# A change to a kernel

A Trainium2 kernel in raw Bass. Each change is traced through the code before it is run; then its result is given, and at the end why.

## The inputs

From the reference program:

~~~python
D_MODEL = 1024
BATCH = 1
SEQ = 256
DEPTH = 2
GRID_W = 64
RMS_EPS = 1e-6
NA_HEADS = 8
NA_HEAD_DIM = 64
NA_WIDTH = NA_HEADS * NA_HEAD_DIM
NA_KR = 8
NA_KC = 16
NA_QC = 16
NA_KCB = 2 * NA_QC
NA_NCB = GRID_W // NA_QC
FN_GROUPS = 8
FN_GROUP_DIM = 64
FN_WIDTH = FN_GROUPS * FN_GROUP_DIM
EVEN_IN = 3 * NA_WIDTH + FN_WIDTH
EVEN_MIX = NA_WIDTH + FN_WIDTH
ML_HEADS = 8
ML_QK_DIM = 64
ML_V_DIM = 128
ML_QK_WIDTH = ML_HEADS * ML_QK_DIM
ML_WIDTH = ML_HEADS * ML_V_DIM
ML_CHUNK = 64
ODD_IN = 2 * ML_QK_WIDTH + 2 * ML_WIDTH + 4 * ML_HEADS
MOE_GROUPS = 4
MOE_EXPERTS_PER_GROUP = 8
MOE_EXPERTS = MOE_GROUPS * MOE_EXPERTS_PER_GROUP
MOE_TOP_K = 2
MOE_FF = 512
MOE_BLOCK = 256
N_EVEN = (DEPTH + 1) // 2
N_ODD = DEPTH // 2
kernel_name = 'hybrid_natten_fnet_mlstm_hmoe_encoder'
_drawn_inputs = setup_inputs
def setup_inputs(seed: int = 0) -> dict:
    key = jax.random.key(seed)
    ks = jax.random.split(key, 21)
    nrm = lambda k, shape, scale: scale * jax.random.normal(k, shape, jnp.float32)
    gate_base = jnp.asarray([0.0, 3.0, 0.0, 3.0], jnp.float32)[None, :, None]
    od_gate_bias = (gate_base + nrm(ks[9], (N_ODD, 4, ML_HEADS), 0.1)).reshape(N_ODD, 4 * ML_HEADS)
    return {
        'x': nrm(ks[0], (BATCH, SEQ, D_MODEL), 1.0),
        'ev_norm': 1.0 + nrm(ks[1], (N_EVEN, D_MODEL), 0.05),
        'ev_w_in': nrm(ks[2], (N_EVEN, D_MODEL, EVEN_IN), D_MODEL ** -0.5),
        'ev_q_gain': 1.0 + nrm(ks[3], (N_EVEN, NA_HEAD_DIM), 0.05),
        'ev_k_gain': 1.0 + nrm(ks[4], (N_EVEN, NA_HEAD_DIM), 0.05),
        'ev_rel_bias': nrm(ks[5], (N_EVEN, NA_HEADS, 2 * NA_KR - 1, 2 * NA_KC - 1), 0.1),
        'ev_w_out': nrm(ks[6], (N_EVEN, EVEN_MIX, D_MODEL), EVEN_MIX ** -0.5),
        'od_norm': 1.0 + nrm(ks[7], (N_ODD, D_MODEL), 0.05),
        'od_w_in': nrm(ks[8], (N_ODD, D_MODEL, ODD_IN), D_MODEL ** -0.5),
        'od_gate_bias': od_gate_bias,
        'od_h_gain': 1.0 + nrm(ks[10], (N_ODD, ML_WIDTH), 0.05),
        'od_w_out': nrm(ks[11], (N_ODD, ML_WIDTH, D_MODEL), ML_WIDTH ** -0.5),
        'moe_norm': 1.0 + nrm(ks[12], (DEPTH, D_MODEL), 0.05),
        'moe_w_rg': nrm(ks[13], (DEPTH, D_MODEL, MOE_GROUPS), D_MODEL ** -0.5),
        'moe_b_rg': nrm(ks[14], (DEPTH, MOE_GROUPS), 0.01),
        'moe_w_re': nrm(ks[15], (DEPTH, D_MODEL, MOE_EXPERTS), D_MODEL ** -0.5),
        'moe_b_re': nrm(ks[16], (DEPTH, MOE_EXPERTS), 0.01),
        'moe_w_gate': nrm(ks[17], (DEPTH, MOE_EXPERTS, D_MODEL, MOE_FF), D_MODEL ** -0.5),
        'moe_w_up': nrm(ks[18], (DEPTH, MOE_EXPERTS, D_MODEL, MOE_FF), D_MODEL ** -0.5),
        'moe_w_down': nrm(ks[19], (DEPTH, MOE_EXPERTS, MOE_FF, D_MODEL), MOE_FF ** -0.5),
    }
def setup_inputs(seed=0):
    import zlib
    import numpy as np
    out = dict(_drawn_inputs(seed))
    spreads = {}
    factors = {}
    for name, (base, spread) in spreads.items():
        noise = np.random.default_rng([zlib.crc32(name.encode()), seed]).standard_normal(out[name].shape)
        drawn = base * np.exp(spread * noise) if base else spread * noise
        out[name] = jnp.asarray(drawn.astype(out[name].dtype))
    for name, factor in factors.items():
        out[name] = (out[name] * factor).astype(out[name].dtype)
    return out
~~~

## The kernel

This version passes the check below. Parts that the changes do not touch are left out, as marked.

~~~python
from contextlib import ExitStack
import numpy as np
import concourse.bass as bass
from concourse import mybir
P = 128
F32 = mybir.dt.float32
I32 = mybir.dt.int32
ALU = mybir.AluOpType
ACT = mybir.ActivationFunctionType
AX = mybir.AxisListType.X
ENG = mybir.EngineType
D = 1024
T = 256
TT = T // P
DC = D // P
EPS = 1e-6
GRID_W = 64
HEADS = 8
HP = HEADS // 2
NA_DH = 64
# ... lines 21 to 24 left out
ML_DV = 128
VE = ML_DV + 1
GROUPS, PER_GROUP, FF = 4, 8, 512
EXPERTS = GROUPS * PER_GROUP
ROUTE = GROUPS + EXPERTS
QUAD = 4
QUADS = EXPERTS // QUAD
CAP = P // QUAD
MAX_ROUNDS = T // CAP
DN_ROWS = FF // P
COLS = D // QUAD
SLOTS = 11
SLOT = 4096
# ... lines 38 to 44 left out
C_IDENT = 0
C_TRI = C_IDENT + P
# ... lines 47 to 58 left out
C_LAYER = max(C0_SIZE, C1_SIZE)
def shape_constants():
# ... lines 61 to 68 left out
    l0 = np.zeros((P, C_LAYER), np.float32)
# ... lines 70 to 85 left out
    l1 = np.zeros((P, C_LAYER), np.float32)
# ... lines 87 to 89 left out
    bw0 = np.where(tt[:, :P] <= s, 0.0, NEG)
    fw1 = np.where(tt[:, :P] >= s, 0.0, NEG)
    l1[:, C1_MASK:C1_SEL] = np.concatenate([fw0, bw1, bw0, fw1], axis=1)
    for h in range(HEADS):
# ... lines 94 to 100 stand in the diff
        def sb(name, width, dt=F32):
            return ctx.enter_context(nc.sbuf_tensor(name, [P, width], dt))
        def sem(name):
            return ctx.enter_context(nc.semaphore(name))
        mem = sb("mem", SLOTS * SLOT + AREA)
        x = sb("x", TT * D)
# ... lines 107 to 110 left out
        w_route = sb("w_route", 2 * DC * ROUTE)
        b_route = sb("b_route", 2 * ROUTE)
# ... lines 113 to 116 left out
        psum = ctx.enter_context(nc.psum_tensor("psum", [P, 8, 512], F32))
        def slot(n):
            return mem[:, PLACE[n] * SLOT:(PLACE[n] + 1) * SLOT]
        def carve(at, sizes):
            views, o = {}, 0
            for name, n in sizes:
                views[name] = at[:, o:o + n]
                o += n
            assert o <= at.shape[1], o
            return views
        area = mem[:, SLOTS * SLOT:SLOTS * SLOT + AREA]
        x3 = x[:, :].rearrange("p (t d) -> p t d", t=TT)
        x_in = slot(6)[:, 0:TT * D].rearrange("p (t d) -> p t d", t=TT)
# ... lines 130 to 132 left out
        def xnT_of(n):
            at = area if n % 2 else slot(4) if n == 0 else slot(3)
            return at[:, 0:DC * T].rearrange("p (c t) -> p c t", c=DC)
        ident = cst[:, C_IDENT:C_TRI]
# ... lines 137 to 141 left out
        def bank(b):
            return psum[:, b, :]
        def mbank(b):
            return psum[:, (b + 4) % 8, :]
        n_a = 4 + 2
        n_c = 6 + 2
# ... lines 148 to 154 stand in the diff
        for ph, n_loads in (("A", n_a), ("B", PIECES), ("C", n_c), ("D", PIECES)):
            for j in range(n_loads):
                if ph in RING and j // 3 == LOOP_AT:
                    continue
                n = DENSE[ph][j] if ph in DENSE else RING[ph][j % SLOTS]
                total[n] += 16
                arrived[ph, j] = (landed[n], total[n])
        def dense_slot(ph, j):
            return slot(DENSE[ph][j])
        def piece_slot(ph, n):
            return slot(RING[ph][n % SLOTS])
# ... lines 166 to 169 left out
                                  else (a["od_w_in"], a["od_w_out"], ORDER_C))
            w, b = (w_in, order[j]) if j < len(order) else (w_out, j - len(order))
            rows = "(p c) n -> p c n" if ph == "C" and j < len(order) else "(c p) n -> p c n"
            return w[0, :, b * 512:(b + 1) * 512].rearrange(rows, p=P)
# ... lines 174 to 179 stand in the diff
        s_gc = sem("gains_copied")
        s_x = sem("x_ready")
        s_xd = sem("x_dealt")
        s_ssq = sem("squares_summed")
# ... lines 184 to 199 left out
        s_qTp = {ph: sem(f"qkT_in_psum_{ph}") for ph in "AC"}
# ... lines 201 to 210 left out
        s_pT = sem("probsT_in_psum")
        s_pTc = sem("probsT_copied")
        s_pv = sem("pv_done")
        s_o = sem("attn_copied")
# ... lines 215 to 224 stand in the diff
        s_gp1 = sem("gate_exp1_ready")
        s_gln = sem("gate_log_ready")
        s_gtk = sem("gates_token_major")
        s_gTp = sem("gatesT_in_psum")
# ... lines 229 to 234 left out
        s_st = sem("st_done")
        s_bc = sem("m_broadcast")
        s_dl = sem("decay_log_ready")
        s_w = sem("decay_exp_ready")
        s_ws = sem("weighted_scores")
        s_nu = sem("num_done")
        s_rd = sem("inv_den_ready")
        s_hf = sem("h_fw_ready")
        s_hb = sem("h_ready")
# ... lines 244 to 247 left out
        s_hTp = sem("hT_in_psum")
        s_hTa = sem("hT_copied")
        A = {**carve(area, [("bias", BIAS_ROWS * HEADS * GRID_W), ("st", 160)]),
             **carve(slot(4), [("xnT", DC * T), ("sq", TT * D)]),
             **carve(slot(5), [("qkT", 8 * T), ("AB", 4 * 2 * T)]),
             **carve(slot(6), [("P", 4 * TT * T), ("PT", 4 * TT * T)]),
             **carve(slot(7), [("u", TT * 2048)]),
# ... lines 255 to 268 stand in the diff
             **carve(area[:, DC * T:DC * T + TT * D], [("L", TT * ROUTE), ("oh", 2 * TT * EXPERTS), ("mask", TT * EXPERTS),
                                                       ("G", TT * EXPERTS), ("rank", TT * EXPERTS), ("st", 64),
                                                       ("Ss", TT * P), ("Gs", TT * P), ("work", 512)])}
        SQ = {0: A["sq"], 1: area[:, DC * T:DC * T + TT * D], 2: C["og"], 3: area[:, DC * T:DC * T + TT * D]}
        u_a = A["u"].rearrange("p (t n) -> p t n", t=TT)
        qkT_a = A["qkT"].rearrange("p (c t) -> p c t", c=8)
# ... lines 275 to 277 left out
        mixT_a = A["mixT"].rearrange("p (c t) -> p c t", c=DC)
        AB = A["AB"].rearrange("p (c n) -> p c n", c=4)
        seqdft = A["lcst"][:, C0_SEQ:C0_CH].rearrange("p (t n) -> p t n", t=TT)
        chdft = A["lcst"][:, C0_CH:C0_MASK].rearrange("p (j n) -> p j n", j=2)
        namask = A["lcst"][:, C0_MASK:C0_SIZE]
        qk_c = C["qk"].rearrange("p (t n) -> p t n", t=TT)
        ve = C["ve"].rearrange("p (t h e) -> p t h e", t=TT, h=HEADS)
        og = C["og"].rearrange("p (t n) -> p t n", t=TT)
        qkT_c = C["qkT"].rearrange("p (c t) -> p c t", c=8)
        W_c = [C[f"W{h}"] for h in range(HEADS)]
        h_c = C["h"].rearrange("p (t n) -> p t n", t=TT)
        fw_c = C["fw"].rearrange("p (b t n) -> p b t n", b=2, t=TT)
        g4_c = C["g4"].rearrange("p (t j r n) -> p t j r n", t=TT, j=4, r=4)
        gtok = C["gtok"].rearrange("p (t n) -> p t n", t=TT)
        gw = C["gw"].rearrange("p (j t d h) -> p j t d h", j=3, t=TT, d=2)
        gT = C["gT"].rearrange("p (j t) -> p j t", j=4)
        F_c = C["F"].rearrange("p (d t) -> p d t", d=2)
        a_c = C["a"].rearrange("p (d t) -> p d t", d=2)
# ... lines 296 to 302 stand in the diff
        sel_c = C["lcst"][:, C1_SEL:C1_SIZE].rearrange("p (h n) -> p h n", h=HEADS)
        L3 = M["L"].rearrange("p (t n) -> p t n", t=TT)
        Ss_m = M["Ss"].rearrange("p (t e s) -> p t e s", t=TT, e=QUAD)
        Gs_m = M["Gs"].rearrange("p (t g s) -> p t g s", t=TT, g=QUAD)
        xT_m = M["xT"].rearrange("p (c s) -> p c s", c=DC)
        hT_m = M["hT"].rearrange("p (k s) -> p k s", k=DN_ROWS)
        h_m = M["h"].rearrange("p (n k) -> p k n", k=DN_ROWS)
        rk3 = M["rank"].rearrange("p (t e) -> p t e", t=TT)
        G3 = M["G"].rearrange("p (t e) -> p t e", t=TT)
# ... lines 312 to 322 left out
        def _(sp):
            sp.dma_start(ident, a["c_common"][:, C_IDENT:C_TRI]).then_inc(s_load["ident"], 16)
# ... lines 325 to 349 left out
            def last_and_more(ph, l):
                s = ms[l]
                n0 = 3 * LOOP_AT
                sp.wait_ge(used[ph], n0 + 3 - SLOTS)
                sp.wait_ge(s["rounds"], 1)
# ... lines 355 to 361 left out
            for n in range(PIECES):
                if n // 3 == LOOP_AT:
                    if n % 3 == 0:
                        last_and_more("B", 0)
                    continue
                if n < 4:
                    sp.wait_ge(used["A"], n + 1)
                elif n == 4:
                    sp.wait_ge(s_qms, 1)
                elif n == 5:
                    sp.wait_ge(s_sc, HP)
                    sp.wait_ge(s_f2, 4)
                elif n < 8:
                    sp.wait_ge(s_o, HP)
                elif n < 10:
                    sp.wait_ge(s_proj["A"], 2 if n == 8 else 4)
                elif n == 10:
                    sp.wait_ge(s_proj["A"], 4)
                else:
                    sp.wait_ge(used["B"], n - SLOTS + 1)
                expert_piece("B", 0, n)
            for j in range(n_c):
                if j < 6:
                    sp.wait_ge(used["B"], PIECES - SLOTS + 1 + j)
                elif j == 6:
                    sp.wait_ge(used["B"], PIECES)
                else:
                    sp.wait_ge(used["C"], 1)
                sp.dma_start(dense_slot("C", j).rearrange("p (c n) -> p c n", c=DC),
                             dense_source("C", j)).then_inc(arrived["C", j][0], 16)
            for n in range(PIECES):
                if n // 3 == LOOP_AT:
# ... lines 394 to 420 stand in the diff
            for g in (0, 2):
                sp.wait_ge(ms[1]["final_v"], g // 2 + 1)
                sp.dma_start(out[0].rearrange("(t p) d -> p t d", p=P)[:, :, g * COLS:(g + 1) * COLS],
# ... lines 424 to 426 left out
        def _(pool):
# ... lines 428 to 444 left out
            pool.tensor_tensor(every, every, namask.unsqueeze(1).broadcast_to([P, BIAS_ROWS * HEADS, GRID_W]),
                               ALU.add).then_inc(s_biasm, 1)
            route = w_route[:, :].rearrange("p (l c n) -> p l c n", l=2, c=DC)
            for l in range(2):
                pool.dma_start(route[:, l, :, 0:GROUPS],
                               a["moe_w_rg"][l].rearrange("(p c) n -> p c n", p=P)).then_inc(s_load["route"], 16)
                pool.dma_start(route[:, l, :, GROUPS:ROUTE],
                               a["moe_w_re"][l].rearrange("(p c) n -> p c n", p=P)).then_inc(s_load["route"], 16)
                pool.dma_start(b_route[:, l * ROUTE:l * ROUTE + GROUPS],
                               bcast(a["moe_b_rg"][l], GROUPS)).then_inc(s_load["route"], 16)
                pool.dma_start(b_route[:, l * ROUTE + GROUPS:(l + 1) * ROUTE],
                               bcast(a["moe_b_re"][l], EXPERTS)).then_inc(s_load["route"], 16)
# ... lines 457 to 464 left out
            pool.wait_ge(used["B"], PIECES)
            pool.dma_start(C["lcst"], a["c_layer1"]).then_inc(s_load["lc1"], 16)
        @block.scalar
        def _(act):
# ... lines 469 to 474 left out
            def norm(n):
# ... lines 476 to 478 left out
                for t in range(TT):
                    if n == 0:
                        act.wait_ge(s_load["x_low" if t else "x"], 16)
                    nc.scalar.activation(sq[:, t * D:(t + 1) * D], (x3 if n else x_in)[:, t], ACT.Square,
                                         accum_out=small[:, 8 + t:9 + t]).then_inc(s_ssq, 1)
                if n % 2:
                    act.wait_ge(s_load["gmoe"], 32)
                    for p in (2, 3):
                        act.wait_ge(s_xTp, 4 * n + p + 1)
                        for k in range(2):
                            c = 2 * p + k
                            nc.scalar.activation(xnT_of(n)[:, c, :], bank(p)[:, k * T:(k + 1) * T], ACT.Copy,
# ... lines 491 to 493 left out
                act.wait_ge(s_rs, n + 1)
            def inv_rms(t):
                return small[:, 14 + t:15 + t]
# ... lines 497 to 505 stand in the diff
                    for c in range(DC // 2):
                        nc.scalar.activation(xT_m[:, c], bank(6)[:, c * P:(c + 1) * P], ACT.Copy,
                                             scale=g_moe[l][:, c:c + 1]).then_inc(s["xT_a"], 1)
                def last_and_more():
                    act.wait_ge(s["rounds"], 1)
                    extra = act.value_load(extra_i[0:1, l:l + 1], min_val=0, max_val=EXPERTS * (MAX_ROUNDS - 1))
                    with act.Fori(0, extra + 1) as i:
# ... lines 513 to 517 left out
                        nc.scalar.activation(M["sg"], bank(4)[:, 0:P], ACT.Silu).then_inc(s["more_act"], 1)
                        nc.scalar.copy(M["GT"], bank(6)[:, 0:T]).then_inc(s["more_act"], 1)
                        act.wait_ge(s["more_pe"], i * 4 + 4)
                        nc.scalar.copy(M["y"], bank(5)[:, 0:COLS]).then_inc(s["more_act"], 1)
                for e in range(STATIC):
# ... lines 523 to 526 left out
                    act.wait_ge(used[ph], 3 * place(e) + 2)
                    nc.scalar.activation(M["sg"], bank(4)[:, 0:P], ACT.Silu).then_inc(s["silu"], 1)
                    act.wait_ge(s["gtp"], e + 1)
                    nc.scalar.copy(M["GT"], bank(6)[:, 0:T]).then_inc(s["gtc"], 1)
                    if e % QUAD == QUAD - 1 and e + 1 != LOOP_AT:
                        copy_chunks((e + 1) // QUAD)
                    act.wait_ge(used[ph], 3 * place(e) + 3)
                    nc.scalar.copy(M["y"], bank(5)[:, 0:COLS]).then_inc(s["y"], 1)
                act.wait_ge(s["done"], 1)
                for g in (1, 3):
                    total_g, x_g = acc_and_x(l, g)
                    nc.scalar.copy(x_g, total_g).then_inc(s["final_a"], 1)
# ... lines 539 to 543 left out
            for b in range(4):
                act.wait_ge(used["A"], b + 1)
                nc.scalar.activation(u_a[:, 0, b * 512:(b + 1) * 512], mbank(2 * b), ACT.Copy,
                                     scale=inv_rms(0)).then_inc(s_ua["A"], 1)
                if b == 0:
                    act.dma_start(A["lcst"], a["c_layer0"]).then_inc(s_load["lc0"], 16)
# ... lines 550 to 562 left out
            def copy_f1(c):
                act.wait_ge(s_f1, c + 1)
                nc.scalar.copy(AB[:, c], mbank(6 + c % 2)).then_inc(s_f1c, 1)
# ... lines 566 to 590 left out
            moe("B", 0)
            norm(2)
            def copy_u(j):
                act.wait_ge(used["C"], j + 1)
                b = ORDER_C[j]
                src = mbank(BANK_C[j])
                if b < 2:
                    nc.scalar.activation(qk_c[:, 0, b * 512:(b + 1) * 512], src, ACT.Copy,
                                         scale=inv_rms(0)).then_inc(s_ua["C"], 1)
                elif b < 4:
                    nc.scalar.activation(ve[:, 0, 4 * (b - 2):4 * (b - 1), 0:ML_DV],
                                         src.rearrange("p (h e) -> p h e", h=4), ACT.Copy,
                                         scale=inv_rms(0)).then_inc(s_ua["C"], 1)
                else:
                    for t in range(TT):
                        nc.scalar.activation(og[:, t, (b - 4) * 512:(b - 3) * 512],
                                             mbank(BANK_C[j] + t), ACT.Sigmoid, scale=inv_rms(t)).then_inc(s_og, 1)
            copy_u(0)
# ... lines 609 to 612 left out
            copy_u(1)
            def decay_exp(h):
                act.wait_ge(s_dl, h + 1)
# ... lines 616 to 618 left out
            copy_u(2)
            for h in range(HEADS):
                decay_exp(h)
            copy_u(3)
            copy_u(4)
            def forward(h):
                act.wait_ge(s_rd, h + 1)
                if h >= 2:
                    act.wait_ge(s_hb, 2 * (h - 1))
                for t in range(TT):
                    nc.scalar.activation(fw_c[:, h % 2, t], bank(0)[:, t * VE:t * VE + ML_DV], ACT.Copy,
                                         scale=C["st"][:, 4 * h + t:4 * h + t + 1]).then_inc(s_hf, 1)
# ... lines 631 to 638 stand in the diff
                nc.scalar.activation(h_stats(80, h), h_stats(80, h), ACT.Sqrt).then_inc(s_hrt, 1)
            def copy_hT(h):
                act.wait_ge(s_hTp, h + 1)
# ... lines 642 to 654 stand in the diff
                    copy_hT(h - 2)
            h_roots(HEADS - 1)
            copy_hT(HEADS - 2)
            copy_hT(HEADS - 1)
            moe("D", 1)
            for g in (1, 3):
                act.wait_ge(ms[1]["final_a"], g // 2 + 1)
# ... lines 662 to 665 left out
        def _(dve):
# ... lines 667 to 671 left out
            def link(ins):
                ins.then_inc(dvc, 1)
                join(1)
            def norm(n):
                def copy_bank(p):
                    dve.wait_ge(s_xTp, 4 * n + p + 1)
                    for k in range(2):
                        c = 2 * p + k
                        V.tensor_scalar(xnT_of(n)[:, c, :], bank(p)[:, k * T:(k + 1) * T], g_norm(n)[:, c:c + 1],
# ... lines 681 to 686 left out
                V.tensor_scalar(small[:, 10:12], small[:, 8:10], 1.0 / D, EPS, ALU.mult, ALU.add).then_inc(s_ms, 1)
# ... lines 688 to 693 left out
            def inv_rms(t):
                return small[:, 14 + t:15 + t]
            def out_proj(ph):
                q = 512 // DC
                for nb in range(2):
                    for t in range(TT):
                        dve.wait_ge(s_proj[ph], 2 * nb + t + 1)
                        dst = x3[:, t].rearrange("p (c q) -> p c q", c=DC)[:, :, nb * q:(nb + 1) * q]
                        V.tensor_tensor(dst, dst, bank(4 + 2 * nb + t).rearrange("p (q c) -> p c q", c=DC),
                                        ALU.add).then_inc(dvc, 1)
                join(4)
                dve.sem_inc(s_x, 1)
            def moe(ph, l):
                s = ms[l]
                st = M["st"]
# ... lines 709 to 717 stand in the diff
                gm = st[:, 8:10]
                link(V.reduce_max(gm, lg, AX))
                gmb = gm.unsqueeze(2).broadcast_to([P, TT, GROUPS])
                ge = st[:, 0:8].rearrange("p (t g) -> p t g", t=TT)
                V.tensor_tensor(ge, lg, gmb, ALU.subtract).then_inc(s["gsub"], 1)
                w = [M["work"][:, j * 64:(j + 1) * 64] for j in range(8)]
                w4 = [v.rearrange("p (t g e) -> p t g e", t=TT, g=GROUPS) for v in w]
                w3 = [v.rearrange("p (t e) -> p t e", t=TT) for v in w]
# ... lines 726 to 731 left out
                link(V.reduce_max(st[:, 10:12], g1, AX))
# ... lines 733 to 735 left out
                for t in range(TT):
                    le = L3[:, t, GROUPS:ROUTE].rearrange("p (g e) -> p g e", g=GROUPS)
                    V.tensor_tensor(w4[2][:, t], le, g2[:, t].unsqueeze(2).broadcast_to([P, GROUPS, PER_GROUP]),
                                    ALU.add).then_inc(dvc, 1)
                join(2)
                oh = [M["oh"][:, j * 64:(j + 1) * 64].rearrange("p (t e) -> p t e", t=TT) for j in range(2)]
                m3 = M["mask"].rearrange("p (t e) -> p t e", t=TT)
                def top(src, vmax):
                    link(V.reduce_max(vmax, src, AX))
                    for t in range(TT):
                        V.scalar_tensor_tensor(w3[4][:, t], src[:, t], vmax[:, t:t + 1], rankw,
                                               ALU.is_equal, ALU.mult).then_inc(dvc, 1)
                    join(2)
                    link(V.reduce_max(st[:, 12:14], w3[4], AX))
                def one_hot(j):
                    for t in range(TT):
                        V.tensor_scalar(oh[j][:, t], w3[4][:, t], st[:, 12 + t:13 + t], None,
                                        ALU.is_equal).then_inc(dvc, 1)
                top(w3[2], st[:, 16:18])
                one_hot(0)
                join(2)
                link(V.scalar_tensor_tensor(w3[5], oh[0], NEG, w3[2], ALU.mult, ALU.add))
                top(w3[5], st[:, 18:20])
                for t in range(TT):
                    V.scalar_tensor_tensor(m3[:, t], w3[4][:, t], st[:, 12 + t:13 + t], oh[0][:, t],
                                           ALU.is_equal, ALU.add).then_inc(s["mask"], 1)
                one_hot(1)
                V.tensor_tensor(st[:, 20:22], st[:, 18:20], st[:, 16:18], ALU.subtract).then_inc(s["esub"], 1)
# ... lines 764 to 771 stand in the diff
                            e = QUAD * q + k
                            if e == STATIC:
                                continue
                            ins = V.tensor_scalar(Ss_m[:, t, k], slotid[:, 0:CAP], rk3[:, t, e:e + 1], inv_rms(t),
                                                  ALU.is_equal, ALU.mult)
                            if e in (QUAD * q + QUAD - 1, STATIC - 1):
                                ins.then_inc(s["sel"], 1)
                def select_gates(e):
                    for t in range(TT):
                        V.tensor_scalar(Gs_m[:, t], slotid[:, 0:CAP].unsqueeze(1).broadcast_to([P, QUAD, CAP]),
                                        rk3[:, t, e:e + 1], G3[:, t, e:e + 1], ALU.is_equal, ALU.mult).then_inc(s["gsel"], 1)
                def copy_chunks(q):
                    dve.wait_ge(s["disp"], 2 * q + 1)
                    for c in range(DC // 2, DC):
# ... lines 786 to 794 stand in the diff
                link(V.tensor_tensor(st[:, 28:30], st[:, 26:28], st[:, 20:22], ALU.mult))
                V.tensor_tensor(w3[6], oh[0], st[:, 26:28].unsqueeze(2).broadcast_to([P, TT, EXPERTS]), ALU.mult).then_inc(dvc, 1)
                V.tensor_tensor(w3[7], oh[1], st[:, 28:30].unsqueeze(2).broadcast_to([P, TT, EXPERTS]), ALU.mult).then_inc(dvc, 1)
                join(2)
# ... lines 799 to 805 stand in the diff
                V.tensor_scalar(extra_i[:, l:l + 1], st[:, 31:32], float(EXPERTS), None, ALU.mult).then_inc(s["rounds"], 1)
                def gated(src, silu, n, done):
                    dve.wait_ge(silu, n)
                    link(V.tensor_tensor(M["h"], src, M["sg"], ALU.mult))
                    V.transpose(hT_m, h_m).then_inc(done, 1)
                def last_and_more():
                    dve.wait_ge(s["rounds"], 1)
                    extra = dve.value_load(extra_i[0:1, l:l + 1], min_val=0, max_val=EXPERTS * (MAX_ROUNDS - 1))
                    with dve.Fori(0, extra + 1) as i:
# ... lines 815 to 817 left out
                        for t in range(TT):
                            here = rk3[:, t, bass.ds(e, 1)].broadcast_to([P, CAP])
                            gate = G3[:, t, bass.ds(e, 1)].unsqueeze(2).broadcast_to([P, QUAD, CAP])
                            one = M["work"][:, t * CAP:(t + 1) * CAP]
                            V.tensor_tensor(one, here, slotid[:, bass.ds(first, CAP)], ALU.is_equal).then_inc(s["more_dve"], 1)
                            dve.wait_ge(s["more_dve"], i * 8 + (3 * t + 1))
                            V.tensor_scalar(Ss_m[:, t, 0], one, inv_rms(t), None, ALU.mult).then_inc(s["more_dve"], 1)
# ... lines 825 to 827 left out
                        V.tensor_tensor(M["h"], bank(4)[:, P:2 * P], M["sg"], ALU.mult).then_inc(s["more_dve"], 1)
# ... lines 829 to 858 left out
            for b in range(4):
                dve.wait_ge(used["A"], b + 1)
                V.tensor_scalar(u_a[:, 1, b * 512:(b + 1) * 512], mbank(2 * b + 1), inv_rms(1), None,
                                ALU.mult).then_inc(s_uv["A"], 1)
                if b == 1:
                    dve.wait_ge(s_qsq, 1)
                    link(V.reduce_sum(st[:, 32:64], A["sq"].rearrange("p (g d) -> p g d", d=NA_DH), AX))
                    V.tensor_scalar(st[:, 0:32], st[:, 32:64], 1.0 / NA_DH, EPS, ALU.mult, ALU.add).then_inc(s_qms, 1)
# ... lines 867 to 869 left out
                    for t in range(TT):
                        qk = u_a[:, t, 0:1024].rearrange("p (g d) -> p g d", d=NA_DH)
                        rs = st[:, 32 + 16 * t:48 + 16 * t].unsqueeze(2).broadcast_to([P, 16, NA_DH])
                        V.tensor_tensor(qk, qk, rs, ALU.mult).then_inc(s_qn, 1)
                    dve.wait_ge(s_load["qkgain"], 64)
                if b == 2:
                    for p in range(4):
                        dve.wait_ge(s_qTp["A"], p + 1)
# ... lines 878 to 886 left out
            def row_max(h):
# ... lines 888 to 890 left out
                for t in range(TT):
                    V.tensor_tensor(P_a[:, h % 4, t].rearrange("p (r k) -> p r k", k=GRID_W),
                                    mbank(h % 4)[:, t * T:(t + 1) * T].rearrange("p (r k) -> p r k", k=GRID_W),
                                    bias_a[:, 2 - 2 * t:6 - 2 * t, h, :], ALU.add).then_inc(dvc, 1)
# ... lines 895 to 935 left out
            def copy_u(j):
                dve.wait_ge(used["C"], j + 1)
                b = ORDER_C[j]
                src = mbank(BANK_C[j] + 1)
                if b < 2:
                    V.tensor_scalar(qk_c[:, 1, b * 512:(b + 1) * 512], src, inv_rms(1), None,
                                    ALU.mult).then_inc(s_uv["C"], 1)
                else:
                    V.tensor_scalar(ve[:, 1, 4 * (b - 2):4 * (b - 1), 0:ML_DV],
                                    src.rearrange("p (h e) -> p h e", h=4), inv_rms(1), None,
                                    ALU.mult).then_inc(s_uv["C"], 1)
# ... lines 947 to 949 left out
            for t in range(TT):
                V.scalar_tensor_tensor(gtok[:, t], mbank(7)[:, t * 32:(t + 1) * 32], inv_rms(t), b_gates[:, :],
                                       ALU.mult, ALU.add).then_inc(dvc, 1)
# ... lines 953 to 960 left out
            V.memset(ve[:, :, :, ML_DV:VE], 1.0).then_inc(s_gtk, 1)
            link(V.memset(C["g4"], 0.0))
            dve.wait_ge(s_gex, 1)
            V.tensor_scalar(gw[:, 1], gw[:, 1], 1.0, None, ALU.add).then_inc(s_gp1, 1)
# ... lines 965 to 980 left out
            for d in range(2):
                lf = gTi[:, d, 1, :] if d == 0 else gTi[:, d, 1, ::-1]
                V.tensor_tensor_scan(way(F_c, d), one8, lf, 0.0, ALU.mult, ALU.add).then_inc(dvc, 1)
# ... lines 984 to 994 left out
            def decay(h):
                dve.wait_ge(s_bc, h // 4 + 1)
                for o, d, stile, t0, n in SEG:
                    V.scalar_tensor_tensor(W_c[h][:, o:o + n], mbank(h % 4)[:, d * T + t0:d * T + t0 + n],
                                           aT[:, 0, d, stile, h:h + 1], mlmask[:, o:o + n], ALU.add, ALU.min).then_inc(dvc, 1)
                join(4)
                dve.sem_inc(s_dl, 1)
            def weigh(h):
                dve.wait_ge(s_w, h + 1)
                dve.wait_ge(s_st, h // 2 + 1)
# ... lines 1005 to 1010 left out
            def inv_den(h):
                dve.wait_ge(s_nu, h + 1)
# ... lines 1013 to 1018 left out
            def both_ways(h):
                dve.wait_ge(s_hf, 2 * (h + 1))
                for t in range(TT):
                    V.scalar_tensor_tensor(h_c[:, t, h * ML_DV:(h + 1) * ML_DV], bank(1)[:, t * VE:t * VE + ML_DV],
                                           st[:, 4 * h + 2 + t:4 * h + 3 + t], fw_c[:, h % 2, t], ALU.mult, ALU.add).then_inc(s_hb, 1)
            def h_mean_squares(h):
                dve.wait_ge(s_hsq, 2 * (h + 1))
                V.tensor_scalar(h_stats(80, h), h_stats(64, h), 1.0 / ML_DV, EPS, ALU.mult, ALU.add).then_inc(s_hms, 1)
            def h_normed(h):
                dve.wait_ge(s_hrt, h + 1)
                link(V.reciprocal(h_stats(64, h), h_stats(80, h)))
                for t in range(TT):
                    o = slice(h * ML_DV, (h + 1) * ML_DV)
                    V.scalar_tensor_tensor(h_c[:, t, o], h_c[:, t, o], st[:, 64 + 8 * t + h:65 + 8 * t + h],
                                           og[:, t, o], ALU.mult, ALU.mult).then_inc(s_hn, 1)
# ... lines 1034 to 1036 left out
            for p in range(4):
                dve.wait_ge(s_qTp["C"], p + 1)
# ... lines 1039 to 1043 left out
            for h in range(HEADS):
# ... lines 1045 to 1053 left out
                if h == 2:
                    copy_u(5)
# ... lines 1056 to 1058 left out
            moe("D", 1)
        @block.tensor
        def _(pe):
            def mm(out_, lhsT, rhs, start=True, stop=True):
                return nc.tensor.matmul(out_, lhsT, rhs, start=start, stop=stop)
            def two_chunks_T(to, p, src):
                for c in range(2):
                    for t in range(TT):
                        k = 2 * p + c
                        last = nc.tensor.transpose(to[:, (2 * c + t) * P:(2 * c + t + 1) * P],
                                                   src[:, t, k * P:(k + 1) * P], ident)
                return last
            def x_T(n):
                if n == 0:
                    for t in range(TT):
                        pe.wait_ge(s_load["x_low" if t else "x"], 16)
                        for c in range(DC):
                            o = (c % 2 * TT + t) * P
                            ins = nc.tensor.transpose(bank(c // 2)[:, o:o + P], x_in[:, t, c * P:(c + 1) * P], ident)
                            if t and c % 2:
                                ins.then_inc(s_xTp, 1)
# ... lines 1080 to 1083 left out
            def dense_block(ph, j, lhs, b0, chunk0=None, chunk_sem=s_xTv):
# ... lines 1085 to 1087 left out
                for t in range(TT):
                    for c in range(DC):
# ... lines 1090 to 1093 left out
                        last = mm(bank(b0 + t), lhs[:, c, t * P:(t + 1) * P], w[:, c, :], c == 0, c == DC - 1)
                last.then_inc(used[ph], 1)
            def moe(ph, l):
                s = ms[l]
                x_T(2 * l + 1)
                pe.wait_ge(s_load["route"], 128)
                route = w_route[:, :].rearrange("p (l c n) -> p l c n", l=2, c=DC)
                for c in range(DC):
                    if c < DC // 2:
# ... lines 1103 to 1111 stand in the diff
                for g in range(QUAD - 1):
                    x_to_sum(g)
# ... lines 1114 to 1120 stand in the diff
                mm(count, ones, m3[:, 0], True, False)
                mm(count, ones, m3[:, 1], False, True).then_inc(s["count"], 1)
                x_to_sum(QUAD - 1).then_inc(s["more_slots"], 1)
                def gather(out_, c, rhs):
                    for t in range(TT):
                        last = mm(out_, x3[:, t, c * P:(c + 1) * P], rhs[t], t == 0, t == TT - 1)
                    return last
                ORDER_R = (*range(DC // 2, DC), *range(DC // 2))
                def one_half(j, w_slot, k, ready=None):
                    for r in ORDER_R:
                        if ready is not None:
                            ready(r)
                        for g in range(QUAD):
                            last = mm(bank(4)[g * CAP:(g + 1) * CAP, j * P:(j + 1) * P], xT_m[:, r, k * CAP:(k + 1) * CAP],
                                      w_slot[:, r * FF + g * P:r * FF + (g + 1) * P], r == ORDER_R[0], r == ORDER_R[-1])
                    return last
                def gate_up(g_slot, u_slot, k, ready=None):
                    for r in ORDER_R:
                        if ready is not None:
                            ready(r)
                        for g in range(QUAD):
# ... lines 1142 to 1144 left out
                            last = mm(bank(4)[g * CAP:(g + 1) * CAP, 0:2 * P].rearrange("p (j n) -> p j n", j=2),
                                      xT_m[:, r, k * CAP:(k + 1) * CAP], both, r == ORDER_R[0], r == ORDER_R[-1])
                    return last
                def keep_going():
                    for _ in range(3):
                        mm(bank(7), ident, cst[:, 0:512])
                def down(d_slot, waits=()):
                    for r in range(DN_ROWS):
                        if waits and r % 2 == 0:
                            pe.wait_ge(*waits[r // 2])
                        for g in range(QUAD):
                            last = mm(bank(5)[g * CAP:(g + 1) * CAP, 0:COLS], hT_m[:, r, :],
                                      d_slot[:, r * D + g * COLS:r * D + (g + 1) * COLS], r == 0, r == DN_ROWS - 1)
                    return last
                def gates_T():
                    for t in range(TT):
                        last = nc.tensor.transpose(bank(6)[:, t * P:(t + 1) * P],
                                                   M["Gs"][:, t * P:(t + 1) * P], ident)
                    return last
                def combine(half_done=None):
                    for t in range(TT):
                        for g in range(QUAD):
                            last = nc.tensor.matmul(bank(g)[:, t * COLS:(t + 1) * COLS], M["GT"][g * CAP:(g + 1) * CAP, t * P:(t + 1) * P],
                                                    M["y"][g * CAP:(g + 1) * CAP, :], start=False, stop=True,
# ... lines 1169 to 1172 left out
                def gather_quad(q):
                    pe.wait_ge(s["sel"], 2 * (q + 1))
                    for half in (1, 0):
                        if half == 0 and q:
                            pe.wait_ge(s["gtc"], QUAD * q)
                        for c in range(4 * half, 4 * half + 4):
                            last = gather(bank(6 + half)[:, c % 4 * P:(c % 4 + 1) * P], c,
                                          [M["Ss"][:, t * P:(t + 1) * P] for t in range(TT)])
                        last.then_inc(s["disp"], 1)
                def last_and_more():
                    g_slot, u_slot, d_slot = (piece_slot(ph, 3 * LOOP_AT + kind) for kind in range(3))
                    pe.wait_ge(s["rounds"], 1)
# ... lines 1185 to 1198 left out
                for e in range(STATIC):
# ... lines 1200 to 1211 left out
                    if e in APART:
                        one_half(0, piece_slot(ph, n), k, chunk_ready if k == 0 else None).then_inc(used[ph], 1)
                    else:
                        pe.wait_ge(*arrived[ph, n + 1])
                        gate_up(piece_slot(ph, n), piece_slot(ph, n + 1), k,
                                chunk_ready if k == 0 else None).then_inc(used[ph], 5 if e == LOOP_AT else 2)
# ... lines 1218 to 1223 left out
                    if e in APART:
                        pe.wait_ge(*arrived[ph, n + 1])
                        one_half(1, piece_slot(ph, n + 1), k).then_inc(used[ph], 1)
# ... lines 1227 to 1231 left out
                    if e == STATIC - 1:
                        down(piece_slot(ph, n + 2), ((s_hd, 16 * (l + 1)), arrived[ph, n + 2])).then_inc(used[ph], 1)
                    else:
                        pe.wait_ge(*arrived[ph, n + 2])
                        down(piece_slot(ph, n + 2)).then_inc(used[ph], 1)
# ... lines 1237 to 1242 left out
            pe.wait_ge(s_load["ident"], 16)
            pe.wait_ge(s_load["gains"], 32)
            nc.tensor.transpose(mbank(3)[:, 0:G_ROWS], g_rows[0:G_ROWS, :], ident[0:G_ROWS, 0:G_ROWS]).then_inc(s_gr, 1)
# ... lines 1246 to 1252 left out
            for p in range(4):
                two_chunks_T(mbank(p), p, u_a).then_inc(s_qTp["A"], 1)
# ... lines 1255 to 1274 left out
            def channel_dft(c):
# ... lines 1276 to 1280 left out
                mm(mbank(7)[:, 0:T], chdft[:, 1, :], AB[:, c, T:2 * T], False, True).then_inc(s_f2, 1)
# ... lines 1282 to 1338 left out
            out_rows(0, 0, range(HP)).then_inc(s_proj["A"], 1)
            out_rows(0, 1, range(HP)).then_inc(s_proj["A"], 1)
            pe.wait_ge(*arrived["A", 5])
            for t in range(TT):
                out_rows(1, t, (*range(HP, DC), *range(HP))).then_inc(s_proj["A"], 1)
# ... lines 1344 to 1386 left out
            pe.wait_ge(s_dl, 4)
            m_on_all(1)
            part(3, 2, 1, range(DC)).then_inc(used["C"], 1)
            pe.wait_ge(s_dl, HEADS)
            for p in range(4):
                two_chunks_T(mbank(p), p, qk_c).then_inc(s_qTp["C"], 1)
# ... lines 1393 to 1395 left out
            def ml_scores(p):
# ... lines 1397 to 1403 left out
                last.then_inc(s_st, 1)
            def numerators(h):
# ... lines 1406 to 1409 left out
                else:
                    pe.wait_ge(s_hf, 2 * h)
                    pe.wait_ge(s_hb, 2 * h)
# ... lines 1413 to 1423 left out
                mm(bb[:, VE:2 * VE], w[:, T + P:2 * T], v[1]).then_inc(s_nu, 1)
            def head_T(h):
# ... lines 1426 to 1434 left out
                last.then_inc(s_hTp, 1)
            def project(h):
# ... lines 1437 to 1441 left out
                for nb in range(2):
                    w = dense_slot("C", 6 + nb).rearrange("p (c n) -> p c n", c=DC)
                    for t in range(TT):
                        last = mm(bank(4 + 2 * nb + t), mixT_c[:, h, t * P:(t + 1) * P], w[:, h, :], h == 0, h == HEADS - 1)
                        if h == HEADS - 1:
                            last.then_inc(s_proj["C"], 1)
# ... lines 1448 to 1459 left out
            part(5, 2, 1, range(4, DC)).then_inc(used["C"], 1)
# ... lines 1461 to 1493 left out
~~~

## The check

Each version is built for the chip and then run in the instruction-level simulator with its race detector on. The run must end, and the outputs must be finite and agree with the reference within bounds. A version can fail by a data race, a semaphore race, a deadlock, NaN or inf, wrong values, a read of memory that it has not written, or a refusal by the build. The simulator fills memory that was never written with NaN and refuses most reads of bytes that still belong to an earlier tile.

## Change 1, to the kernel above

~~~diff
--- before.py
+++ after.py
@@ -94,7 +94,7 @@
         l1[h % 4 * 32 + h, C1_SEL + h * P:C1_SEL + (h + 1) * P] = 1.0
     return common, l0, l1
 AREA = 4128
-PLACE = (0, 1, 2, 3, 4, 5, 8, 9, 6, 10, 7)
+PLACE = (0, 2, 4, 6, 8, 10, 9, 7, 5, 3, 1)
 def build(nc, a, out):
     ctx = ExitStack()
     with ctx:
@@ -148,7 +148,7 @@
         ORDER_C = (0, 1, 4, 5, 2, 3)
         BANK_C = (0, 2, 4, 6, 4, 6)
         DENSE = {"A": (0, 1, 2, 3, 8, 9), "C": (8, 9, 10, 0, 1, 2, 7, 8)}
-        RING = {"B": tuple(range(SLOTS)), "D": (0, 4, 1, 2, 3, 9, 6, 10, 5, 7, 8)}
+        RING = {"B": tuple(range(SLOTS)), "D": (0, 1, 2, 9, 10, 4, 6, 5, 7, 8, 3)}
         landed = [sem(f"landed_{n}") for n in range(SLOTS)]
         used = {ph: sem(f"used_{ph}") for ph in "ABCD"}
         total, arrived = [0] * SLOTS, {}
@@ -174,6 +174,8 @@
         s_load = {n: sem(f"loaded_{n}") for n in
                   ("x", "x_low", "ident", "cst", "lc0", "lc1", "bias", "qkgain", "gains", "gmoe", "route", "gates")}
         s_half = sem("landed_A_first_half")
+        s_route = sem("logit_parts_in_psum")
+        s_routec = sem("logit_parts_copied")
         s_hd = sem("half_of_last_down_landed")
         s_warm = sem("warm_tile_ready")
         s_gr = sem("gains_in_psum")
@@ -215,10 +217,11 @@
         s_proj = {ph: sem(f"projected_{ph}") for ph in "AC"}
         def moe_sems(l):
             return {n: sem(f"{n}_{l}") for n in
-                    ("logits", "gsub", "gexp", "esub", "eexp", "mask", "rank", "count", "rounds",
+                    ("mask", "rounds",
                      "sel", "gsel", "disp", "xT_a", "xT_v", "silu", "hT", "gtp", "gtc", "y", "done", "final_a", "final_v",
                      "more_slots", "more_done", "more_landed", "more_pe", "more_act", "more_dve")}
-        ms = [moe_sems(0), moe_sems(1)]
+        once_a_layer = {n: sem(n) for n in ("logits", "gsub", "gexp", "esub", "eexp", "rank", "count")}
+        ms = [{**moe_sems(l), **once_a_layer} for l in range(2)]
         s_gt = sem("gates_done")
         s_gab = sem("gate_abs_ready")
         s_gex = sem("gate_exp_ready")
@@ -255,14 +258,12 @@
              **carve(slot(10), [("mixT", DC * T), ("lcst", C_LAYER)])}
         C = {**carve(area, [("gtok", TT * 32), ("gw", 3 * TT * 16), ("gT", 4 * T), ("F", 2 * T), ("a", 2 * T),
                             ("nM", 2 * T), ("E", 2 * T), ("aT", 64), ("st", 160)]),
-             **carve(slot(9), [(f"W{h}", 3 * T) for h in range(HEADS // 2)]),
-             **carve(slot(10), [(f"W{h}", 3 * T) for h in range(HEADS // 2, HEADS)]),
-             **carve(slot(3), [("xnT", DC * T), ("qkT", 8 * T)]),
-             **carve(slot(4), [("qk", TT * 1024), ("lcst", C_LAYER)]),
-             **carve(slot(5), [("og", TT * D), ("h", TT * D)]),
-             **carve(slot(6), [("ve", TT * HEADS * VE), ("fw", 2 * TT * P)])}
-        C["mixT"] = area[:, TT * 32 + 3 * TT * 16:][:, 0:DC * T]
-        C["squares"] = area[:, TT * 32 + 3 * TT * 16 + DC * T:][:, 0:4 * TT * P]
+             **carve(slot(9), [(f"W{h}", 3 * T) for h in range(5)]),
+             **carve(slot(10), [(f"W{h}", 3 * T) for h in range(5, HEADS)]),
+             **carve(slot(3), [("xnT", DC * T), ("qk", TT * 1024)]),
+             **carve(slot(4), [("ve", TT * HEADS * VE), ("lcst", C_LAYER)]),
+             **carve(slot(5), [("og", TT * D), ("qkT", 8 * T)]),
+             **carve(slot(6), [("fw", 2 * TT * P), ("h", TT * D)])}
         C["g4"] = area[:, TT * 32 + 3 * TT * 16 + 4 * T:][:, 0:TT * 4 * P]
         M = {**carve(area[:, 0:DC * T], [("xT", DC * P), ("GT", TT * P), ("y", COLS), ("sg", P), ("h", P),
                                          ("hT", DN_ROWS * CAP)]),
@@ -296,7 +297,7 @@
         nM = C["nM"].rearrange("p (d t) -> p d t", d=2)
         E_c = C["E"].rearrange("p (d t) -> p d t", d=2)
         aT = C["aT"].rearrange("p (k d t h) -> p k d t h", k=2, d=2, t=TT)
-        mixT_c = C["mixT"].rearrange("p (c t) -> p c t", c=DC)
+        mixT_c = C["qk"].rearrange("p (c t) -> p c t", c=DC)
         def h_stats(o, h):
             return C["st"][:, o:o + 2 * HEADS].rearrange("p (t h) -> p t h", t=TT)[:, :, h]
         mlmask = C["lcst"][:, C1_MASK:C1_SEL]
@@ -394,27 +395,16 @@
                     if n % 3 == 0:
                         last_and_more("D", 1)
                     continue
-                if n == 0:
-                    sp.wait_ge(used["C"], 4)
-                elif n == 1:
-                    sp.wait_ge(s_qTp["C"], 4)
-                    sp.wait_ge(s_dl, HEADS)
-                elif n < 4:
-                    sp.wait_ge(used["C"], n + 3)
-                elif n == 4:
-                    sp.wait_ge(s_st, HEADS // 2)
-                elif n == 5:
-                    sp.wait_ge(s_nu, HEADS // 2)
+                if n < 3:
+                    sp.wait_ge(used["C"], n + 4)
+                elif n < 6:
+                    sp.wait_ge(s_nu, HEADS)
                 elif n == 6:
-                    sp.wait_ge(s_nu, HEADS)
-                    sp.wait_ge(s_hb, 2 * HEADS)
+                    sp.wait_ge(s_hTp, HEADS)
                 elif n == 7:
-                    sp.wait_ge(s_nu, HEADS)
-                elif n == 8:
                     sp.wait_ge(s_hn, 2 * HEADS)
-                    sp.wait_ge(s_hTp, HEADS)
                 elif n < 11:
-                    sp.wait_ge(s_proj["C"], 2 if n == 9 else 4)
+                    sp.wait_ge(s_proj["C"], 2 if n == 8 else 4)
                 else:
                     sp.wait_ge(used["D"], n - SLOTS + 1)
                 expert_piece("D", 1, n)
@@ -497,9 +487,13 @@
             def moe(ph, l):
                 s = ms[l]
                 norm(2 * l + 1)
-                act.wait_ge(s["gsub"], 1)
+                act.wait_ge(s_route, l + 1)
+                for o in (0, 64):
+                    ins = nc.scalar.copy(M["work"][o:o + ROUTE, 0:T], bank(4)[o:o + ROUTE, 0:T])
+                ins.then_inc(s_routec, 1)
+                act.wait_ge(s["gsub"], l + 1)
                 nc.scalar.activation(M["st"][:, 0:8], M["st"][:, 0:8], ACT.Exp).then_inc(s["gexp"], 1)
-                act.wait_ge(s["esub"], 1)
+                act.wait_ge(s["esub"], l + 1)
                 nc.scalar.activation(M["st"][:, 20:22], M["st"][:, 20:22], ACT.Exp).then_inc(s["eexp"], 1)
                 def copy_chunks(q):
                     act.wait_ge(s["disp"], 2 * q + 2)
@@ -631,8 +625,7 @@
             def h_squares(h):
                 act.wait_ge(s_hb, 2 * (h + 1))
                 for t in range(TT):
-                    o = (h % 4 * TT + t) * P
-                    nc.scalar.activation(C["squares"][:, o:o + P], h_c[:, t, h * ML_DV:(h + 1) * ML_DV],
+                    nc.scalar.activation(C["qk"][:, (2 * h + t) * P:(2 * h + t + 1) * P], h_c[:, t, h * ML_DV:(h + 1) * ML_DV],
                                          ACT.Square, accum_out=C["st"][:, 64 + 8 * t + h:65 + 8 * t + h]).then_inc(s_hsq, 1)
             def h_roots(h):
                 act.wait_ge(s_hms, h + 1)
@@ -642,13 +635,12 @@
                 nc.scalar.activation(mixT_c[:, h, :], bank(2 + h % 2)[:, 0:T], ACT.Copy,
                                      scale=g_cols[:, G_HEADS + h:G_HEADS + h + 1]).then_inc(s_hTa, 1)
             for h in range(HEADS):
-                if h == 3:
-                    copy_u(5)
                 forward(h)
                 if h:
                     h_roots(h - 1)
                 h_squares(h)
                 if h == 3:
+                    copy_u(5)
                     copy_hT(0)
                     copy_hT(1)
                 elif h > 3:
@@ -709,9 +701,9 @@
                 norm(2 * l + 1)
                 dve.wait_ge(s_load["route"], 128)
                 dve.wait_ge(s_load["cst"], 16)
-                dve.wait_ge(s["logits"], 1)
-                for t in range(TT):
-                    V.scalar_tensor_tensor(L3[:, t], bank(4 + t)[:, 0:ROUTE], inv_rms(t),
+                dve.wait_ge(s["logits"], l + 1)
+                for t in range(TT):
+                    V.scalar_tensor_tensor(L3[:, t], bank(4 + t)[:, T:T + ROUTE], inv_rms(t),
                                            b_route[:, l * ROUTE:(l + 1) * ROUTE], ALU.mult, ALU.add).then_inc(dvc, 1)
                 join(2)
                 lg = L3[:, :, 0:GROUPS]
@@ -764,8 +756,8 @@
                 join(2)
                 dve.wait_ge(s["mask"], 2)
                 link(V.tensor_scalar(w3[6], m3, 1e4, -1e4, ALU.mult, ALU.add))
-                dve.wait_ge(s["rank"], 1)
-                link(V.tensor_tensor(rk3, bank(4)[:, 288:352].rearrange("p (t e) -> p t e", t=TT), w3[6], ALU.add))
+                dve.wait_ge(s["rank"], l + 1)
+                link(V.tensor_tensor(rk3, bank(4)[:, 320:384].rearrange("p (t e) -> p t e", t=TT), w3[6], ALU.add))
                 def select(q):
                     for t in range(TT):
                         for k in range(QUAD):
@@ -786,9 +778,9 @@
                         V.tensor_scalar(xT_m[:, c], bank(7)[:, c % 4 * P:(c % 4 + 1) * P],
                                         g_moe[l][:, c:c + 1], None, ALU.mult).then_inc(s["xT_v"], 1)
                 select(0)
-                dve.wait_ge(s["gexp"], 1)
+                dve.wait_ge(s["gexp"], l + 1)
                 link(V.reduce_sum(st[:, 22:24], ge, AX))
-                dve.wait_ge(s["eexp"], 1)
+                dve.wait_ge(s["eexp"], l + 1)
                 link(V.tensor_scalar(st[:, 24:26], st[:, 20:22], 1.0, None, ALU.add))
                 link(V.tensor_tensor(st[:, 24:26], st[:, 24:26], st[:, 22:24], ALU.mult))
                 link(V.reciprocal(st[:, 26:28], st[:, 24:26]))
@@ -799,7 +791,7 @@
                 link(V.tensor_tensor(G3, w3[6], w3[7], ALU.add))
                 select_gates(0)
                 copy_chunks(0)
-                dve.wait_ge(s["count"], 1)
+                dve.wait_ge(s["count"], l + 1)
                 link(V.reduce_max(st[:, 30:31], bank(5)[:, 64:96], AX))
                 link(V.tensor_tensor(st[:, 32:40], thr, st[:, 30:31].broadcast_to([P, MAX_ROUNDS]), ALU.is_lt))
                 link(V.reduce_sum(st[:, 31:32], st[:, 32:40], AX))
@@ -1103,9 +1095,15 @@
                         pe.wait_ge(s_xTv, (l + 1) * DC + l * DC // 2 + c + 1)
                     else:
                         pe.wait_ge(s_xTa, l * DC // 2 + c - DC // 2 + 1)
-                    for t in range(TT):
-                        last = mm(bank(4 + t)[:, 0:ROUTE], xnT_of(1)[:, c, t * P:(t + 1) * P],
-                                  route[:, l, c, :], c == 0, c == DC - 1)
+                    o = c % 2 * 64
+                    last = mm(bank(4)[o:o + ROUTE, 0:T], route[:, l, c, :], xnT_of(1)[:, c, :], c < 2, c >= DC - 2)
+                last.then_inc(s_route, 1)
+                parts = M["work"][:, 0:T]
+                pe.wait_ge(s_routec, l + 1)
+                for t in range(TT):
+                    for o in (0, 64):
+                        last = mm(bank(4 + t)[:, T:T + ROUTE], parts[o:o + ROUTE, t * P:(t + 1) * P],
+                                  ident[o:o + ROUTE, o:o + ROUTE], o == 0, o == 64)
                 last.then_inc(s["logits"], 1)
                 def x_to_sum(g):
                     return mm(bank(g).rearrange("p (t q c) -> p t q c", t=TT, c=DC), ident, x_by_rows(g))
@@ -1114,7 +1112,7 @@
                 pe.wait_ge(s_load["cst"], 16)
                 pe.wait_ge(s["mask"], 2)
                 m3 = M["mask"].rearrange("p (t e) -> p t e", t=TT)
-                rank, count = bank(4)[:, 288:352], bank(5)[:, 64:96]
+                rank, count = bank(4)[:, 320:384], bank(5)[:, 64:96]
                 mm(rank[:, 0:32], tri, m3[:, 0])
                 mm(rank[:, 32:64], ones, m3[:, 0], True, False)
                 mm(rank[:, 32:64], tri, m3[:, 1], False, True).then_inc(s["rank"], 1)
~~~

### Trace

1. The diff in order.
- `PLACE`: a new map from slot number to place in `mem`.
- `RING["D"]`: becomes (0,1,2,9,10,4,6,5,7,8,3).
- New semaphores `s_route`, `s_routec`. Seven semaphores become shared by both layers (`once_a_layer`).
- `C` views: W0-4 in slot 9, W5-7 in slot 10, xnT+qk in 3, ve+lcst in 4, og+qkT in 5, fw+h in 6. `mixT_c` and the squares lie on `C["qk"]`.
- SP: new waits for phase D pieces 0..10.
- ACT: copies of bank 4 to `M["work"]`, waits with `l + 1`, squares address, `copy_u(5)` after `h_squares(3)`.
- DVE: logits read at `T:T+ROUTE`, rank at 320:384, waits with `l + 1`.
- PE: routing transposed on two column halves, then an identity matmul; rank at 320:384.

2. `PLACE` holds 0..10 once each, so no slots coincide. `gate_up` uses a `both` operand over two slots, whose lines are left out. The Trainium skill (SBUF) says a step of 32768 elements fails, which is 8 slots of 4096. Ring B neighbours have places 0,2,4,6,8,10,9,7,5,3,1: steps of at most 2. Ring D has places 0,2,4,3,1,8,9,10,7,5,6, then 0: the largest is 1 to 8, 7*4096 = 28672. That fits. Negative steps existed before (ring B slots 9 to 10 were places 10 to 7).

3. Carve sizes. Slot 9: 5*768 = 3840. Slot 10: 2304. Slot 3: 2048+2048 = 4096. Slot 5: 2048+2048 = 4096. Slot 6: 512+2048. Slot 4: ve 2*8*129 = 2064 plus `C_LAYER`. The mask holds 256+256+128+128 = 768 and the selectors 8*128 = 1024, so C1 is 1792. C0 appears to be 1024+256+64 = 1344. The sum 3856 is under 4096. The assert holds.

4. Are the phase C homes free when written? Dense C takes 8,9,10,0,1,2,7,8. Slots 3..6 are ring B slots, and `copy_u` waits on `used["C"]`, which PE raises after all of B. `lcst` waits `used["B"]` at PIECES. W4 moves from slot 10 (dense block 2) to slot 9 (block 1), released earlier than before. `SQ[2]` is still `og`, the low half of slot 5, and qkT is the high half.

5. Phase D waits.
- n=0,1,2 in slots 0,1,2: dense blocks 3,4,5, released at `used["C"]` 4,5,6. The wait is n+4.
- n=3,4,5 in slots 9,10,4: W, ve and lcst. `s_nu` 8 is after the last numerators. The mask was read before `s_dl` 8, which PE waited for.
- n=6 in slot 6: fw and h. `s_hTp` 8 follows the last head transpose. Square reads feed `s_hsq`, then DVE's chain to `s_hn`.
- n=7 in slot 5: og is last read by `h_normed`, `s_hn` 16. qkT was read before `s_st`, on which `weigh` waited.
- n=8 in slot 7: output block 0, `s_proj` 2. n=9 in slot 8: `s_proj` 4. n=10 in slot 3: mixT, `s_proj` 4.
Each wait covers every reader seen.

6. Do squares damage mixT? Square h writes qk columns 256h+128t; mixT row h is columns 256h..256h+255. Only the same head coincides, and `copy_hT(h)` waits `s_hTp`, which descends from the same head's `s_hsq`. For h=0, qk itself was read by the transposes that precede the numerators. Head 7 ends at column 2048. Closed.

7. `copy_u(5)` on ACT reads mbank(6) = bank 2 and writes ve heads 4..7 for t=0. `forward(3)` needs `s_rd` 4, hence numerators(3), which use only ve heads 0..3. `h_squares(3)` needs `s_hb` 8, which DVE gives after `forward(3)`. Neither needs the copy. Then `copy_hT(0)` follows it. Two risks: PE may wait for this copy before numerators(3) (deadlock), or may have relied on `s_hf` 8 to imply it (race). The PE waits near numerators(4) and in `head_T` are left out. Nothing printed shows either fault.

8. Transposed routing. `lhsT` is [128,36], `rhs` [128,256], output 36 partitions at o=0 or 64 of bank 4. c=0 and c=1 start, c=6 and c=7 stop. The Trainium skill (PSUM) says a start clears a bank over the quadrants written: quadrants 0,1 for o=0 and 2,3 for o=64. The two groups do not clear each other. ACT copies rows 0..35 and 64..99 after `s_route`; PE meanwhile waits on `s_routec`, so bank 4 has no second user. Only the second copy increments; ScalarE is a strict FIFO, and the kernel signals DVE groups by their last instruction likewise.

9. The second stage: bank(4+t), columns 256..291, K=36 from partitions 0 and 64, with `ident[o:o+36,o:o+36]`. It sums both halves and yields token-major logits. All operand rows were written, starts are aligned to 64, and the start and stop flags are correct. Do two row tiles then write one bank with only queue order? Yes: o=0 and o=64 lie in different 64-row groups, and the Trainium skill (PSUM) says concurrent writes from different row tiles to one bank × quadrant collide. `combine` gives each row group its own bank. Whether this pair counts as unordered depends on the tile mode and on whether the detector follows same-engine matmuls; the printed lines name no tile position. This stays open as a risk.

10. `M["work"]` lies at area columns 3016..3527, within `SQ` for odd norms, already written by the same engine before `s_rs`. DVE first uses `work` after `logits`, which PE raises after reading `parts`. The layer 1 overlay on E and aT is covered as `SQ[3]` already rewrote those columns. Rank 320..383 misses 256..291, and count 64..95 of bank 5 misses its logits.

11. Shared semaphores: each gets one increment per layer, and the printed waits use l+1. The layer 1 `gsub` increment follows layer 0's `gexp`, so it cannot meet the older wait; the same holds for esub/eexp, rank, count and logits. ACT's new `s_route` wait comes after its own xnT copies, and DVE's copies do not need the route, so there is no cycle.

12. Weighing: buffers, flags and counts agree. The riskiest new access is the pair of row-tile accumulations into one bank, closed only by PE's program order, with the `copy_u(5)` move second. The arithmetic equals the old sum in another order. The forecast is a pass, with a bank conflict or race as the main alternative.

Verdict before the run: it passes the check (chance of passing: 69 in 100).

### Result

The version failed with a data race.

~~~text
PsumBankConflict: PSUM bank conflict (core 0): PE WRITE(psum) and the earlier PE WRITE(psum) both use PSUM bank 4, partitions 0-31, and nothing orders them: the earlier instruction is PE instruction #237 and engine PE is only synchronized with PE instructions through #236. PSUM collision: two Tensor Engine matmuls from different row tiles (stationary operands at SBUF partitions 0 and 64, tiling mode 64x128) write the same PSUM bank quadrant (partitions 0-127 and 0-127) without ordering. The PE array runs different row tiles of one tiling mode concurrently; on trn2 this is NRT error 1004 (PSUM_COLLISION) at 4 or more fp32 columns per matmul and silently wrong sums at 1-2 columns.
Prior Instruction I-3152 :  PE Matmult wait:S[logit_parts_copied]>=1 out=[dt.float32@psum_set+2304:[[4096, 128], [1, 36]]] in=[dt.float32@cst_set:[[712, 36], [1, 36]], dt.float32@mem_set+48072:[[49184, 36], [1, 128]]] start_tensor_calc=True stop_tensor_calc=False tile_size=(64, 128) tile_position=(0, 0) 
Current Instruction I-3153 :  PE Matmult out=[dt.float32@psum_set+2304:[[4096, 128], [1, 36]]] in=[dt.float32@cst_set+45632:[[712, 36], [1, 36]], dt.float32@mem_set+3195848:[[49184, 36], [1, 128]]] start_tensor_calc=False stop_tensor_calc=True tile_size=(64, 128) tile_position=(64, 0) 
~~~

## Trying a fix

Step 9 found this fault and left it open: its pair of identity matmuls is I-3152 and I-3153, tile positions (0, 0) and (64, 0), both writing bank 4 at `psum_set+2304`. The repair must give both terms one row tile, for each `t`.

~~~diff
--- before.py
+++ after.py
@@ -1103,6 +1103,6 @@
                 for t in range(TT):
                     for o in (0, 64):
-                        last = mm(bank(4 + t)[:, T:T + ROUTE], parts[o:o + ROUTE, t * P:(t + 1) * P],
-                                  ident[o:o + ROUTE, o:o + ROUTE], o == 0, o == 64)
+                        last = mm(bank(4 + t)[:, T:T + ROUTE], parts[:, t * P:(t + 1) * P],
+                                  ident[:, o:o + ROUTE], o == 0, o == 64)
                 last.then_inc(s["logits"], 1)
                 def x_to_sum(g):
~~~

Both matmuls now contract all 128 partitions, so they share one row tile and queue order suffices. Columns `o:o + ROUTE` of `ident` pick the same rows as before. Rows 36..63 and 100..127 of `parts` meet only zeros and must be finite: the odd norm's squares cover area columns 3016..3271 on every partition. The main remaining risk is the moved `copy_u(5)`, whose PE waits are left out; a pass remains likelier. Chance of passing: 71 in 100.

The patched version passed the check.

The pass confirms that a full 128-row contraction removes the conflict, for both values of `t`. It cures the fault, since one row tile needs only queue order. The text before the patch said that the repair must use one row tile; a semaphore wait between the two matmuls of each pair would have ordered them too. The transposed first stage in two column halves stays; only the 64-row tiles of the second are given up. That `sq` is `SQ[n]`, on which the finiteness of the uncopied rows rests, was taken from left-out lines. The patched version was not run on a chip.

## Why change 1 failed

The deciding rule stands in the message and in the Trainium skill (PSUM): different row tiles must not write one bank and quadrant at the same time, and software has to keep them apart. The pair for `t` = 1 writes bank 5 in the same shape; the failing run stopped before reporting on it.

Before the change every routing matmul read `xnT_of(1)[:, c, t * P:(t + 1) * P]` over all 128 partitions, so each bank was written from one row tile.

A chip would be harmed too: the same page measured the collision error for two row tiles at widths that these outputs exceed.

The trace in hindsight. Step 9 reached the exact pair, cited the collision rule, and then left it "open as a risk" because "the printed lines name no tile position". None needs naming. The Trainium skill (TensorE) takes the row position from where `lhsT` and `rhs` start in SBUF, and `parts[o:o + ROUTE, ...]` starts at 0 and 64. The PSUM rule leaves it to software to synchronize two row tiles in one bank, so "whether the detector follows same-engine matmuls" was no ground for doubt. With no wait between the two matmuls, the fault could be read from the printed lines.

Step 12 repeated the error: "closed only by PE's program order" closes nothing between row tiles of one tiling mode. Step 9's comparison with `combine`, which uses `bank(g)` for each row group, already showed the pattern that the new code broke.

The `copy_u(5)` move, named as the second risk, is kept in the patched version, which passed; under this check it showed neither the deadlock nor the race that step 7 feared.

To carry over. When a change adds matmuls of one tiling mode whose stationary operands start in different row groups, check that they do not write one PSUM bank and quadrant, whether or not they accumulate or share columns, or that a wait or an explicit drain separates the writes. Program order on the Tensor Engine does not serve between row tiles of one tiling mode; it is enough once all the matmuls that write there use one row tile.
